# A change to a kernel

A Trainium2 kernel in Tile. Each change is traced through the code before it is run; then its result is given, and at the end why.

## The inputs

From the reference program:

~~~python
D_MODEL = 2048
BATCH = 1
SEQ = 512
DEPTH = 1
DEC_BATCH = 8
DEC_SEQ = 1
PAST_LEN = 4096
PAGE_SIZE = 128
HEAD_DIM = 64
D_MIX = D_MODEL
D_ATTN = D_MIX // 2
D_CONV = D_MIX - D_ATTN
N_HEADS = D_ATTN // HEAD_DIM
CONV_GROUPS = D_CONV // HEAD_DIM
CONV_WIDTH = 3
D_FF = 4 * D_MODEL
DILATED_CONFIGS = ((128, 1), (512, 4), (2048, 16))
ATTN_WINDOW = max(w for w, _ in DILATED_CONFIGS)
N_BUCKETS = 32
MAX_DISTANCE = 2048
Q_BLOCK = 128
EPS = 1e-6
ATTN_SCALE = HEAD_DIM ** -0.5
D_IN = 3 * D_ATTN + 3 * D_CONV
kernel_name = "hymba_dilated_swa_shortconv_decoder_step"
_drawn_inputs = setup_inputs
def setup_inputs(seed: int = 0) -> dict:
    key = jax.random.key(seed)
    ks = jax.random.split(key, 17)
    wb = min(ATTN_WINDOW, PAST_LEN)
    f32 = jnp.float32
    def nrm(k, shape, scale=1.0):
        return jax.random.normal(k, shape, f32) * scale
    return {
        "x_prompt": nrm(ks[0], (BATCH, SEQ, D_MODEL)),
        "x_sample": nrm(ks[1], (DEC_BATCH, DEC_SEQ, D_MODEL)),
        "state_attn_k": nrm(ks[2], (DEPTH, DEC_BATCH, wb, N_HEADS, HEAD_DIM)),
        "state_attn_v": nrm(ks[3], (DEPTH, DEC_BATCH, wb, N_HEADS, HEAD_DIM)),
        "state_conv": nrm(ks[4], (DEPTH, DEC_BATCH, CONV_WIDTH - 1, D_CONV)),
        "rel_bias": nrm(ks[5], (N_BUCKETS, N_HEADS), 0.5),
        "norm_mix": 1.0 + nrm(ks[6], (DEPTH, D_MODEL), 0.05),
        "w_in": nrm(ks[7], (DEPTH, D_MODEL, D_IN), D_MODEL ** -0.5),
        "q_norm": 1.0 + nrm(ks[8], (DEPTH, HEAD_DIM), 0.05),
        "k_norm": 1.0 + nrm(ks[9], (DEPTH, HEAD_DIM), 0.05),
        "conv_w": nrm(ks[10], (DEPTH, CONV_WIDTH, D_CONV), CONV_WIDTH ** -0.5),
        "attn_out_norm": 1.0 + nrm(ks[11], (DEPTH, D_ATTN), 0.05),
        "conv_out_norm": 1.0 + nrm(ks[12], (DEPTH, D_CONV), 0.05),
        "w_out": nrm(ks[13], (DEPTH, D_MIX, D_MODEL), D_MIX ** -0.5),
        "norm_mlp": 1.0 + nrm(ks[14], (DEPTH, D_MODEL), 0.05),
        "w_up": nrm(ks[15], (DEPTH, D_MODEL, D_FF), D_MODEL ** -0.5),
        "w_down": nrm(ks[16], (DEPTH, D_FF, D_MODEL), 0.8 * D_FF ** -0.5),
    }
def setup_inputs(seed=0):
    import zlib
    import numpy as np
    out = dict(_drawn_inputs(seed))
    spreads = {}
    factors = {}
    for name, (base, spread) in spreads.items():
        noise = np.random.default_rng([zlib.crc32(name.encode()), seed]).standard_normal(out[name].shape)
        drawn = base * np.exp(spread * noise) if base else spread * noise
        out[name] = __import__('jax').numpy.asarray(drawn.astype(out[name].dtype))
    for name, factor in factors.items():
        out[name] = (out[name] * factor).astype(out[name].dtype)
    return out
~~~

## The kernel

This version passes the check below.

~~~python
import math
from collections import deque
from functools import partial
from itertools import chain
from contextlib import ExitStack
import numpy as np
import concourse.bass as bass
import concourse.tile as tile
from concourse import mybir
from concourse._compat import with_exitstack
import concourse._compat as _compat
def _warn_once_fixed(msg, *args, **kwargs):
    kwargs.pop("level", None)
    pass
_compat.warn_once_per_call_stack = _warn_once_fixed
_compat.log.warn_once_per_call_stack = _warn_once_fixed
try:
    import concourse.bass as _b
    _b.log.warn_once_per_call_stack = _warn_once_fixed
except Exception:
    pass
F32 = mybir.dt.float32
F32R = mybir.dt.float32r
AF = mybir.ActivationFunctionType
OP = mybir.AluOpType
AX = mybir.AxisListType
D = 2048
SEQ = 512
NB = 8
TOK = SEQ + NB
HT = TOK // 2
H = 16
E = 64
DA = H * E
FF = 8192
WB = 2048
KT = D // 128
EPS = 1e-6
NEG = -1e30
N_BUCKETS = 32
CONFIGS = ((128, 1), (512, 4), (2048, 16))
LN_EXP_SET = 6
G0 = [128 - p for p in range(128)]
G1 = [512 - 4 * p for p in range(96)] + [0]
G2 = [2048 - 16 * p for p in range(96)]
GROUPS = ((1920, 1, 128), (1536, 4, 96), (0, 16, 96))
NP = (128, 97, 96)
GOFF = (0, 128, 225)
NKEY = 321
def _buckets(dist):
    n_exact = N_BUCKETS // 2
    dist = np.asarray(dist)
    large = n_exact + (np.log(np.maximum(dist, 1) / n_exact) / np.log(2048 / n_exact)
                       * (N_BUCKETS - n_exact)).astype(np.int32)
    large = np.minimum(large, N_BUCKETS - 1)
    return np.where(dist < n_exact, dist, large).astype(np.int32)
def _count(d):
    return sum(1 for w, s in CONFIGS if d >= 0 and d <= w and d % s == 0)
def _dist_constants(dists):
    oh = np.zeros((N_BUCKETS, len(dists)), np.float32)
    lc = np.full((len(dists),), NEG, np.float32)
    bk = _buckets(np.maximum(dists, 0))
    for i, d in enumerate(dists):
        n = _count(d)
        if n:
            oh[bk[i], i] = 1.0
            lc[i] = math.log(n)
    return oh, lc
@with_exitstack
def hymba_kernel(ctx, tc, xT, wi, wo, wu, wd, state_k, state_v, sconv, relb, relrep, ohp, lcp, ohd, lcd,
                 gains, qkg, convw, yT, okT, ovT, ocp, oks, ovs, ocs):
    nc = tc.nc
    V, S, P, T, SP = nc.vector, nc.scalar, nc.gpsimd, nc.tensor, nc.sync
    cst = ctx.enter_context(tc.tile_pool(name="cst", bufs=1))
    sl = ctx.enter_context(tc.tile_pool(name="sl", bufs=3))
    wk = ctx.enter_context(tc.tile_pool(name="wk", bufs=1))
    dr = ctx.enter_context(tc.tile_pool(name="dr", bufs=1, space=bass.MemoryType.DRAM))
    p1 = ctx.enter_context(tc.tile_pool(name="p1", bufs=2, space=bass.MemoryType.PSUM))
    p2_scope = ExitStack()
    p2 = p2_scope.enter_context(tc.tile_pool(name="p2", bufs=2, space=bass.MemoryType.PSUM))
    ctx.enter_context(tc.manual_schedule())
    S.add_instruction(mybir.InstLoadActFuncSet(name=nc.get_next_instruction_name(),
                                               act_func_set_id=LN_EXP_SET, ins=[], outs=[]))
    def wt(shape=(128, 2, HT), name="w"):
        return wk.tile(list(shape), F32, name=name, tag="w", bufs=16)
    def gt(shape, name="g"):
        return wk.tile(list(shape), F32, name=name, tag="g", bufs=4)
    def flat(t):
        return t.rearrange("p a b -> p (a b)")
    R0 = cst.tile([128, 2, 8, 2, HT], F32R, name="R0")
    R1 = cst.tile([128, 2, 8, 2, HT], F32R, name="R1")
    R2 = cst.tile([128, 2, 8, 2, HT], F32R, name="R2", tag="R2")
    R3 = cst.tile([128, 8, 2, HT], F32, name="R3", tag="R3")
    R0f, R1f, R2f = (r.rearrange("p a b c d -> p (a b c d)") for r in (R0, R1, R2))
    stream = []
    stream += [wi[0, 0], wi[8, 0], wi[0, 1], wi[8, 1]]
    for o in [t * 8 + j for j in range(8) for t in (0, 1, 2)][2:] + [t * 8 + j for j in range(8) for t in (3, 5, 4)]:
        stream += [wi[o, 0], wi[o, 1]]
    out_order = [k for i in range(8) for k in (i, i + 8)]
    stream += [wo[1, o] for o in range(16)] + [wo[0, o] for o in out_order]
    NS = len(stream)
    raws, his, los = {}, {}, {}
    pos = [0]
    LA = 2
    CL = (WB - 1) * DA // 16
    CC = CL // 23
    copies = [(src, dst, b, i) for b in range(NB) for src, dst in ((state_k, oks), (state_v, ovs)) for i in range(23)]
    copies = deque(copies)
    def copy_chunk():
        if copies:
            src, dst, b, i = copies.popleft()
            a = bass.AP(tensor=src.tensor, offset=src.offset + (b * WB + 1) * DA + i * CC, ap=[[CL, 16], [1, CC]])
            o = bass.AP(tensor=dst.tensor, offset=dst.offset + b * WB * DA + i * CC, ap=[[CL, 16], [1, CC]])
            SP.dma_start(o, a)
    def load(i):
        if i < NS and i not in raws:
            raws[i] = sl.tile([128, 8, 128], F32, name="raw", bufs=3)
            SP.dma_start(raws[i], stream[i])
    def split_part(i, h):
        S.activation(his[i][:, h], raws[i][:, h], AF.Copy)
        V.tensor_tensor(los[i][:, h], raws[i][:, h], his[i][:, h].bitcast(F32), OP.subtract)
    def split(i):
        if i < NS and i not in his:
            load(i)
            his[i] = sl.tile([128, 8, 128], F32R, name="whi")
            los[i] = sl.tile([128, 8, 128], F32R, name="wlo")
            split_part(i, slice(0, 8))
            del raws[i]
    def next_half():
        i = pos[0]
        pos[0] += 1
        split(i)
        split(i + 1)
        load(i + LA + 1)
        if i >= 12 and not 46 <= i < 96:
            copy_chunk()
            if i % 5 == 0:
                copy_chunk()
        return his.pop(i), los.pop(i)
    bg, bgn = deque(), deque()
    done = {"scores": 0}
    def advance(q):
        while q:
            try:
                next(q[0])
                return
            except StopIteration:
                q.popleft()
    def step():
        for e in bgn:
            e[0] -= 1
        if bgn and bgn[0][0] < 0 and done["scores"] >= bgn[0][1]:
            try:
                next(bgn[0][2])
            except StopIteration:
                bgn.popleft()
        advance(bg)
    def drain():
        while bg or bgn:
            step()
    def wait(n):
        for _ in range(n):
            yield
    def mm():
        return p1.tile([128, 2, 512], F32, name="mm", bufs=2)
    def wtile():
        return p2.tile([128, 512], F32, name="pw", bufs=2)
    def stile():
        return p2.tile([128, 512], F32, name="pS", bufs=2)
    def block(ps, wh, wl, k, xh, xl, start, stop, bgs=True):
        for n, (a, b) in enumerate(((wh, xh), (wh, xl), (wl, xh))):
            for t in range(2):
                T.matmul(ps[t][:, :HT] if isinstance(ps, tuple) else ps[:, t, :HT], a[:, k, :], b[:, t, :],
                         start=start and n == 0, stop=stop and n == 2)
                if bgs and (n, t) in ((1, 0), (2, 1)):
                    step()
        if bgs and k == 3:
            split(pos[0] + 1)
    g_all = cst.tile([128, 3, KT], F32, name="g_all")
    S.dma_start(g_all, gains)
    xt = {}
    def load_x(k):
        xt[k] = wt(name="xt")
        SP.dma_start(xt[k], xT[:, k])
    relt = cst.tile([32, H], F32, name="relt")
    S.dma_start(relt, relb)
    oh = gt([32, 640], name="oh")
    S.dma_start(oh, ohp)
    lc = gt([H, 640], name="lc")
    S.dma_start(lc, lcp)
    load_x(0)
    for i in range(2):
        raws[i] = sl.tile([128, 8, 128], F32, name="raw", bufs=3)
    for h in range(2):
        for i in range(2):
            SP.dma_start(raws[i][:, 4 * h:4 * h + 4], stream[i][:, 4 * h:4 * h + 4])
        load_x(1 + 2 * h)
        load_x(2 + 2 * h)
    load_x(5)
    load(2)
    load_x(6)
    load_x(7)
    qkgt = cst.tile([128, 2], F32, name="qkgt")
    cwt = cst.tile([128, 3, 8], F32, name="cwt")
    sct = cst.tile([128, 8, 2, NB], F32, name="sct")
    ident = cst.tile([128, 128], F32, name="ident")
    P.memset(ident, 1.0)
    P.affine_select(ident, ident, pattern=[[-1, 128]], compare_op=OP.is_equal, fill=0.0, base=0,
                    channel_multiplier=1)
    bd = cst.tile([128, 128], F32R, name="bd")
    V.memset(bd.bitcast(F32), 0.0)
    V.memset(bd[0:64, 0:64].bitcast(F32), 1.0 / E)
    V.memset(bd[64:128, 64:128].bitcast(F32), 1.0 / E)
    ones_d = cst.tile([128, 128], F32, name="ones_d")
    V.memset(ones_d, 1.0 / D)
    st = wtile()
    for _ in range(6):
        T.matmul(st[:, :128], ones_d, ones_d, start=True, stop=True)
    ones_a = cst.tile([128, 128], F32, name="ones_a")
    V.memset(ones_a, 1.0 / DA)
    sel = cst.tile([128, 64], F32, name="sel")
    V.memset(sel, 0.0)
    V.memset(sel[:, 31:32], 1.0)
    epst = cst.tile([128, 1], F32, name="epst")
    V.memset(epst, EPS)
    def rsqrt(out, st, tmp):
        S.activation(tmp, st, AF.Ln, bias=epst)
        S.activation(tmp, tmp, AF.Exp, scale=-0.5)
        V.scalar_tensor_tensor(out, st, EPS, tmp, op0=OP.add, op1=OP.mult)
        V.scalar_tensor_tensor(out, out, -0.5, tmp, op0=OP.mult, op1=OP.mult)
        V.scalar_tensor_tensor(out, out, 1.5, tmp, op0=OP.add, op1=OP.mult)
    def rstd_gen(out, accs, ones, lead=0):
        yield from wait(lead)
        for t in range(2):
            st = wtile()
            for i, acc in enumerate(accs):
                T.matmul(st[:, :HT], ones, acc[:, t, :], start=i == 0, stop=i == len(accs) - 1)
            tmp = wk.tile([128, HT], F32, name="h", bufs=4)
            rsqrt(out[:, t, :], st[:, :HT], tmp)
            yield
    def split_act(hi, lo, src, g):
        S.activation(hi, src, AF.Copy, scale=g)
        V.scalar_tensor_tensor(lo, src, g, hi.bitcast(F32), op0=OP.mult, op1=OP.subtract)
    def xg(k):
        r = R0 if k < 8 else R1
        return r[:, 0, k % 8], r[:, 1, k % 8]
    accs = [wt(name="acc") for _ in range(2)]
    ps0 = [mm(), mm()]
    def x_tile(k):
        if k + 8 < KT:
            load_x(k + 8)
        x = xt.pop(k)
        hi, lo = xg(k)
        split_act(hi, lo, x, g_all[:, 0, k:k + 1])
        acc = accs[k % 2]
        sq = acc if k < 2 else wt(name="sq")
        if k < 2:
            P.tensor_tensor(sq, x, x, OP.mult)
        else:
            S.activation(sq, x, AF.Square)
            V.tensor_tensor(acc, acc, sq, OP.add)
    scr_rr = dr.tile([H, 640], F32, name="scr_rr")
    scr_T = dr.tile([128, 8, 2, 512], F32, name="scr_T")
    scr_qkv = dr.tile([NB, 3, DA], F32, name="scr_qkv")
    in_scr = set()
    def toeplitz(j):
        in_scr.add(j)
        SP.dma_start(scr_T[:, j].rearrange("p h c -> h p c"),
                     bass.AP(tensor=scr_rr.tensor, offset=scr_rr.offset + 2 * j * 640 + 127,
                             ap=[[640, 2], [-1, 128], [1, 512]]))
    def load_T(j):
        assert j in in_scr
        TB[j] = gt([128, 2, 512], name="T")
        SP.dma_start(TB[j], scr_T[:, j])
    rr = gt([H, 640], name="rr")
    def bias_rows(t):
        st = wtile()
        T.matmul(st[:H, :320], relt, oh[:, t * 320:(t + 1) * 320], start=True, stop=True)
        V.tensor_tensor(rr[:, t * 320:(t + 1) * 320], st[:H, :320], lc[:, t * 320:(t + 1) * 320], OP.add)
    rstd = wt(name="rstd")
    for i in range(2):
        his[i] = sl.tile([128, 8, 128], F32R, name="whi")
        los[i] = sl.tile([128, 8, 128], F32R, name="wlo")
    his[3], los[3] = (R2f[:, i * 1024:(i + 1) * 1024].rearrange("p (k n) -> p k n", k=8) for i in range(2))
    x_tile(0)
    for i in range(2):
        split_part(i, slice(0, 4))
    x_tile(1)
    for k in range(KT):
        if k + 2 < KT:
            x_tile(k + 2)
        if k == 0:
            for i in range(2):
                split_part(i, slice(4, 8))
                del raws[i]
            load(3)
        elif k == 3:
            split(2)
            load(4)
            for t_, src in ((qkgt, qkg), (cwt, convw), (sct, sconv)):
                SP.dma_start(t_, src)
        elif k == 5:
            split_part(3, slice(0, 8))
            del raws[3]
            load(5)
            load(6)
        elif k in (7, 8):
            bias_rows(k - 7)
        elif k == 9:
            split(4)
            load(7)
        elif k == 11:
            SP.dma_start(scr_rr, rr)
        elif k == 12:
            split(5)
            toeplitz(0)
            toeplitz(1)
        hi, lo = xg(k)
        for i in range(2):
            wi_ = i + (2 if k >= 8 else 0)
            block(ps0[i], his[wi_], los[wi_], k % 8, hi, lo, k == 0, k == KT - 1, bgs=False)
    for _ in rstd_gen(rstd, accs, ones_d):
        pass
    for i in range(4):
        del his[i], los[i]
    pos[0] = 4
    V.tensor_scalar(qkgt[:, 0:1], qkgt[:, 0:1], E ** -0.5, None, op0=OP.mult)
    qh, ql, kh, kl = (R2f[:, i * TOK:(i + 1) * TOK] for i in range(4))
    pth = R2f[:, 2080:2080 + 2048].rearrange("p (s t) -> p s t", s=4)
    ptl = R2f[:, 4128:4128 + 2048].rearrange("p (s t) -> p s t", s=4)
    vv = R2f[:, 6176:6176 + 1024].rearrange("p (h s c e) -> p h s c e", h=2, s=4, c=2)
    def late(j, tb):
        if tb < 2 and j < 7:
            return flat(R3[:, 7])[:, 128 * tb:128 * tb + 256]
        if tb == 2 and j < 6:
            return flat(R3[:, 6])
        return wt((128, 512), name="lg")
    RAW, TB = {}, {}
    def norm_gen(j, raw, sq, gain, hi, lo, k_out):
        for t in range(2):
            st = wtile()
            for i in range(2):
                T.matmul(st[:, :HT], bd, sq[i][:, t, :], start=i == 0, stop=i == 1)
            yield from wait(3)
            r0 = wk.tile([128, HT], F32, name="h", bufs=4)
            S.activation(r0, st[:, :HT], AF.Ln, bias=epst)
            S.activation(r0, r0, AF.Exp, scale=-0.5)
            t1 = wk.tile([128, HT], F32, name="h", bufs=4)
            V.scalar_tensor_tensor(t1, st[:, :HT], EPS, r0, op0=OP.add, op1=OP.mult)
            V.scalar_tensor_tensor(raw[:, t, :], raw[:, t, :], gain, r0, op0=OP.mult, op1=OP.mult)
            V.scalar_tensor_tensor(t1, t1, -0.5, r0, op0=OP.mult, op1=OP.mult)
            V.scalar_tensor_tensor(raw[:, t, :], t1, 1.5, raw[:, t, :], op0=OP.add, op1=OP.mult)
            yield from wait(3)
        S.activation(hi, flat(raw), AF.Copy)
        V.tensor_tensor(lo, flat(raw), hi.bitcast(F32), OP.subtract)
        if k_out is not None:
            SP.dma_start(k_out, flat(raw)[:, :SEQ])
        done["norm", j] = done.get(("norm", j), 0) + 1
    def attn_gen(j):
        while done.get(("norm", j)) != 2:
            yield
        if j not in TB:
            load_T(j)
        yield from wait(1 if j else 10)
        st = wtile()
        for i in range(3):
            T.transpose(st[:NB, i * 128:(i + 1) * 128], flat(RAW[i, j])[:, SEQ:], ident)
        yield from wait(3)
        stg = wt((NB, 3, 128), name="stg")
        S.activation(stg.rearrange("p a b -> p (a b)"), st[:NB, :384], AF.Copy)
        SP.dma_start(scr_qkv[:, :, j * 128:(j + 1) * 128], stg)
        st = wtile()
        for s in range(4):
            T.transpose(st[:, s * 128:(s + 1) * 128], flat(RAW[2, j])[:, s * 128:(s + 1) * 128], ident)
        yield from wait(3)
        sv = st.rearrange("p (s h e) -> p h s e", s=4, h=2)
        S.activation(vv[:, :, :, 0], sv, AF.Copy)
        V.tensor_tensor(vv[:, :, :, 1], sv, vv[:, :, :, 0].bitcast(F32), OP.subtract)
        yield
        pt = {}
        def products(tbs):
            ss = [stile() for _ in range(2)]
            out, c = {}, 0
            for tb in tbs:
                w = (tb + 1) * 128
                q = slice(tb * 128, (tb + 1) * 128)
                for n, (a, b) in enumerate(((qh, kh), (qh, kl), (ql, kh))):
                    for hp in range(2):
                        r = slice(hp * E, (hp + 1) * E)
                        T.matmul(ss[hp][:, c:c + w], a[r, q], b[r, :w], start=n == 0, stop=n == 2,
                                 skip_group_check=True)
                        out[tb, hp] = ss[hp][:, c:c + w]
                c += w
            return out
        def score(hp, tb, s):
            w = (tb + 1) * 128
            lg = late(j, tb) if hp else wt((128, 512), name="lg")
            sm = wk.tile([128, 4], F32, name="sm", bufs=8)
            V.tensor_tensor_reduce(out=lg[:, :w], in0=s[:, :w], in1=TB[j][:, hp, 512 - w:], scale=1.0, scalar=-3e38,
                                   op0=OP.add, op1=OP.max, accum_out=sm[:, 0:1])
            V.tensor_scalar(sm[:, 1:2], sm[:, 0:1], -1.0, None, op0=OP.mult)
            S.activation(lg[:, :w], lg[:, :w], AF.Exp, bias=sm[:, 1:2], accum_out=sm[:, 2:3])
            pt[hp, tb] = lg, sm
        def norm_p(hp, tb):
            w = (tb + 1) * 128
            lg, sm = pt[hp, tb]
            V.reciprocal(sm[:, 3:4], sm[:, 2:3])
            V.tensor_scalar(lg[:, :w], lg[:, :w], sm[:, 3:4], None, op0=OP.mult)
        def trans(hp, tb):
            lg, sm = pt.pop((hp, tb))
            st = stile() if (hp, tb) in ((0, 3), (1, 0)) else wtile()
            for s in range(tb + 1):
                T.transpose(st[:, s * 128:(s + 1) * 128], lg[:, s * 128:(s + 1) * 128], ident)
            sv = st.rearrange("p (s t) -> p s t", s=4)[:, :tb + 1]
            q = slice(tb * 128, (tb + 1) * 128)
            S.activation(pth[:, :tb + 1, q], sv, AF.Copy)
            V.tensor_tensor(ptl[:, :tb + 1, q], sv, pth[:, :tb + 1, q].bitcast(F32), OP.subtract)
        def pv(hp):
            st = stile()
            for s in range(4):
                for n, b in enumerate((pth, ptl)):
                    T.matmul(st[:, s * 128:], vv[:, hp, s].rearrange("p c e -> p (c e)"), b[:, s, s * 128:],
                             start=s == 0 and n == 0, stop=s == 3 and n == 1, skip_group_check=True)
                yield
            r = slice(hp * E, (hp + 1) * E)
            o = flat(R3[:, j])[r, :SEQ]
            S.activation(o, st[:E, :], AF.Copy)
            V.tensor_tensor(o, st[E:, :], o, OP.add)
            yield
        for tb in range(4):
            if tb != 1:
                ss = products((0, 1) if tb == 0 else (tb,))
            for hp in range(2):
                score(hp, tb, ss[tb, hp])
            yield from wait(4)
            if tb == 3:
                done["scores"] = j + 1
            for hp in range(2):
                norm_p(hp, tb)
            yield from wait(4)
            if tb:
                trans(0, tb - 1)
            yield from wait(3)
        if j < 6:
            toeplitz(j + 2)
        trans(0, 3)
        yield from wait(5)
        yield from pv(0)
        for tb in range(4):
            trans(1, tb)
            yield from wait(4)
        yield from wait(2)
        yield from pv(1)
    def ev_qkv(t, j, ps):
        raw = wt(name="raw")
        RAW[t, j] = raw
        if isinstance(ps, tuple):
            for h in range(2):
                V.tensor_tensor(raw[:, h], ps[h][:, :HT], rstd[:, h], OP.mult)
        else:
            V.tensor_tensor(raw, ps[:, :, :HT], rstd, OP.mult)
        if t == 1 and j:
            load_T(j)
        if t < 2:
            sh, sl_ = (wk.tile([128, 2, HT], F32R, name="sq", tag=g_, bufs=n_) for g_, n_ in (("w", 16), ("g", 4)))
            S.activation(sh, raw, AF.Square)
            sq = wt(name="tmp")
            P.tensor_tensor(sq, raw, raw, OP.mult)
            P.tensor_tensor(sl_, sq, sh.bitcast(F32), OP.subtract)
            hi, lo = (qh, ql) if t == 0 else (kh, kl)
            bgn.append([24 if j else 30, j, norm_gen(j, raw, (sh, sl_), qkgt[:, t:t + 1], hi, lo, okT[:, j] if t else None)])
        else:
            SP.dma_start(ovT[:, j], flat(raw)[:, :SEQ])
            bg.append(attn_gen(j))
    def proj(ev, ps=None):
        ps = ps or mm()
        for h in range(2):
            wh, wl = next_half()
            for k in range(8):
                hi, lo = xg(8 * h + k)
                block(ps, wh, wl, k, hi, lo, h == 0 and k == 0, h == 1 and k == 7)
        ev(ps)
    ev_qkv(0, 0, ps0[0])
    ev_qkv(1, 0, ps0[1])
    for j in range(8):
        for t in range(3):
            if j or t == 2:
                proj(lambda ps: ev_qkv(t, j, ps), None if j else (stile(), wtile()))
    def dec_gen():
        yield from wait(20)
        new_k, new_v = scr_qkv[:, 1], scr_qkv[:, 2]
        for src, dst in ((new_k, oks), (new_v, ovs)):
            SP.dma_start(bass.AP(tensor=dst.tensor, offset=dst.offset + (WB - 1) * DA, ap=[[WB * DA, NB], [1, DA]]), src)
        tiles = {}
        def load_q(b):
            for i in range(2):
                tiles["q", b, i] = wt((128, 8, E), name="qb")
                SP.dma_start(tiles["q", b, i].rearrange("p h e -> p (h e)"),
                             bass.AP(tensor=scr_qkv.tensor, offset=scr_qkv.offset + b * 3 * DA + i * 512,
                                     ap=[[0, 128], [1, 512]]))
        def load_kv(src, new, kind, b, g):
            r0, dr_, n = GROUPS[g]
            t = gt([128, H, E], name="kv")
            tiles[kind, b, g] = t
            f = t.rearrange("p h e -> p (h e)")
            SP.dma_start(f[:n], bass.AP(tensor=src.tensor, offset=src.offset + (b * WB + r0) * DA,
                                        ap=[[dr_ * DA, n], [1, DA]]))
            if g == 1:
                SP.dma_start(f[96:97], new[b:b + 1])
        sc = wt((128, 3, 128), name="sc")
        items = [(b, g) for b in range(NB) for g in range(3)]
        def pre(n):
            if n < len(items):
                b, g = items[n]
                if g == 0:
                    load_q(b)
                load_kv(state_k, new_k, "k", b, g)
        pre(0)
        pre(1)
        yield from wait(12)
        for n in range(len(items) + 1):
            if n < len(items):
                b, g = items[n]
                t = tiles["k", b, g]
                for i in range(2):
                    V.tensor_tensor(t[:NP[g], 8 * i:8 * i + 8], t[:NP[g], 8 * i:8 * i + 8],
                                    tiles["q", b, i][:NP[g]], OP.mult)
            yield from wait(8)
            if n:
                b, g = items[n - 1]
                t = tiles.pop(("k", b, g))
                V.tensor_reduce(sc[:NP[g], g, b * H:(b + 1) * H], t[:NP[g]], axis=AX.X, op=OP.add)
            pre(n + 2)
            yield from wait(3)
        yield from wait(12)
        st = wtile()
        for g in range(3):
            T.transpose(st[:, GOFF[g]:GOFF[g] + NP[g]], sc[:NP[g], g, :], ident[:NP[g], :NP[g]])
        oh = gt([32, NKEY], name="oh")
        SP.dma_start(oh, ohd)
        lc = wt((128, NKEY), name="lc")
        SP.dma_start(lc, lcd)
        rp = wt((32, 128), name="rp")
        SP.dma_start(rp, relrep)
        yield from wait(12)
        sb = stile()
        T.matmul(sb[:, :NKEY], rp, oh, start=True, stop=True)
        yield from wait(2)
        V.tensor_tensor(lc, sb[:, :NKEY], lc, OP.add)
        sm = wk.tile([128, 4], F32, name="sm", bufs=8)
        lg = wt((128, NKEY), name="lg")
        V.tensor_tensor_reduce(out=lg, in0=st[:, :NKEY], in1=lc, scale=1.0, scalar=-3e38,
                               op0=OP.add, op1=OP.max, accum_out=sm[:, 0:1])
        V.tensor_scalar(sm[:, 1:2], sm[:, 0:1], -1.0, None, op0=OP.mult)
        S.activation(lg, lg, AF.Exp, bias=sm[:, 1:2], accum_out=sm[:, 2:3])
        yield from wait(2)
        yield from wait(2)
        V.reciprocal(sm[:, 3:4], sm[:, 2:3])
        V.tensor_scalar(lg, lg, sm[:, 3:4], None, op0=OP.mult)
        yield from wait(9)
        st = wtile()
        for g in range(3):
            T.transpose(st[:NP[g], g * 128:(g + 1) * 128], lg[:, GOFF[g]:GOFF[g] + NP[g]], ident)
        pT = wt((128, 3, 128), name="pT")
        yield from wait(2)
        for g in range(3):
            S.activation(pT[:NP[g], g, :], st[:NP[g], g * 128:(g + 1) * 128], AF.Copy)
        loaded = set()
        def prev(n):
            if n < len(items) and n not in loaded:
                loaded.add(n)
                load_kv(state_v, new_v, "v", *items[n])
        od = wtile()
        prev(0)
        prev(1)
        yield from wait(12)
        for n in range(len(items) + 1):
            if n < len(items):
                b, g = items[n]
                t = tiles["v", b, g]
                w = pT[:NP[g], g, b * H:(b + 1) * H]
                V.tensor_tensor(t[:NP[g]], t[:NP[g]], w[:, :, None].to_broadcast([NP[g], H, E]), OP.mult)
            yield from wait(6)
            if n and items[n - 1][1]:
                b, g = items[n - 1]
                a = tiles["v", b, 0]
                V.tensor_tensor(a[:NP[g]], a[:NP[g]], tiles.pop(("v", b, g))[:NP[g]], OP.add)
                if g == 2:
                    a = tiles.pop(("v", b, 0)).rearrange("p h e -> p (h e)")
                    yield from wait(10 if b < NB - 1 else 14)
                    for c in range(4):
                        T.matmul(od[32 * c:32 * c + 32, :256], sel[:, 31 - b:63 - b], a[:, 256 * c:256 * c + 256],
                                 start=b == 0, stop=b == NB - 1, skip_group_check=True)
                    prev(n + 2)
            prev(n + 2)
            yield from wait(3)
        os = wt((128, 256), name="os")
        S.activation(os, od[:, :256], AF.Copy)
        yield from wait(4)
        st = wtile()
        for f in range(2):
            T.transpose(st[:, f * 128:(f + 1) * 128], os[:, f * 128:(f + 1) * 128], ident)
        yield from wait(2)
        for f in range(2):
            S.activation(R3.rearrange("p (c f) a b -> p f c (a b)", f=2)[:, f, :, SEQ:],
                         st[:, f * 128:(f + 1) * 128].rearrange("p (c b) -> p c b", c=4)[:, :, :NB], AF.Copy)
    cp_o = cst.tile([128, 8, 2], F32, name="cp_o")
    cs_o = cst.tile([128, 8, 2, NB], F32, name="cs_o")
    CV = {}
    def ev_conv(t, j, ps):
        if t == 0:
            CV["v"] = wt(name="vc")
            V.tensor_tensor(CV["v"], ps[:, :, :HT], rstd, OP.mult)
        elif t == 1:
            gc = wt(name="gc")
            V.tensor_tensor(gc, ps[:, :, :HT], rstd, OP.mult)
            up = wt((128, TOK + 2), name="up")
            P.memset(up[:, 0:2], 0.0)
            V.tensor_tensor(up[:, 2:], flat(gc), flat(CV.pop("v")), OP.mult)
            y = wt(name="y")
            yf = flat(y)
            V.tensor_scalar(yf, up[:, 2:], cwt[:, 2, j:j + 1], None, op0=OP.mult)
            for i in (1, 0):
                V.scalar_tensor_tensor(yf[:, :SEQ], up[:, i:i + SEQ], cwt[:, i, j:j + 1], yf[:, :SEQ],
                                       op0=OP.mult, op1=OP.add)
                V.scalar_tensor_tensor(yf[:, SEQ:], sct[:, j, i, :], cwt[:, i, j:j + 1], yf[:, SEQ:],
                                       op0=OP.mult, op1=OP.add)
            P.tensor_copy(cp_o[:, j, :], up[:, SEQ:SEQ + 2])
            P.tensor_copy(cs_o[:, j, 0, :], sct[:, j, 1, :])
            P.tensor_copy(cs_o[:, j, 1, :], up[:, SEQ + 2:])
            CV["y"] = y
        else:
            c = wt(name="c")
            V.tensor_tensor(c, ps[:, :, :HT], rstd, OP.mult)
            V.tensor_tensor(c, c, CV.pop("y"), OP.mult)
            split_act(R2[:, 0, j], R2[:, 1, j], c, g_all[:, 1, 8 + j:9 + j])
            if j == 0:
                CV["acc"] = wt(name="acc_c")
                S.activation(CV["acc"], c, AF.Square)
            else:
                sq = wt(name="sq")
                S.activation(sq, c, AF.Square)
                V.tensor_tensor(CV["acc"], CV["acc"], sq, OP.add)
    bg.append(dec_gen())
    for j in range(8):
        for t in range(3):
            proj(lambda ps: ev_conv(t, j, ps))
    drain()
    S.dma_start(ocp, cp_o)
    S.dma_start(ocs, cs_o)
    X1 = {k: (gt([128, 2, 2, HT], name="x1") if k % 2 == 0 else None) for k in range(8)}
    def x1(k):
        return X1[k - k % 2][:, k % 2] if k < 8 else R3[:, k - 8]
    rstd_c = wt(name="rstd_c")
    rstd_a = wt(name="rstd_a")
    def o_gen():
        acc = wt(name="acc_a")
        for k in range(8):
            sq = wt(name="sq") if k else acc
            S.activation(sq, R3[:, k], AF.Square)
            if k:
                V.tensor_tensor(acc, acc, sq, OP.add)
            yield from wait(4)
        yield from rstd_gen(rstd_a, [acc], ones_a, 8)
        for k in range(8):
            V.tensor_tensor(R3[:, k], R3[:, k], rstd_a, OP.mult)
            split_act(R0[:, 0, k], R0[:, 1, k], R3[:, k], g_all[:, 1, k:k + 1])
            yield from wait(14)
    bg.append(rstd_gen(rstd_c, [CV["acc"]], ones_a, 11))
    bg.append(o_gen())
    for o in range(16):
        xr = wt(name="xr")
        SP.dma_start(xr, xT[:, o])
        ps = mm()
        wh, wl = next_half()
        for k in range(8):
            block(ps, wh, wl, k, R2[:, 0, k], R2[:, 1, k], k == 0, k == 7)
        tmp = wt(name="tmp")
        V.tensor_tensor(tmp, ps[:, :, :HT], rstd_c, OP.mult)
        if o == 15:
            drain()
        V.tensor_tensor(x1(o), tmp, xr, OP.add)
    OPS = ("B11", "T1", "T2", "B21", "T3", "B22", "T4")
    scr_x1 = dr.tile([128, KT, 2, HT], F32, name="scr_x1")
    scr_a = dr.tile([128, 8, 7, 4, HT], F32, name="scr_a")
    def slot(flat_ap, n, kts):
        size = 2 * kts * HT
        v = flat_ap[:, n * size:(n + 1) * size].rearrange("p (h k n) -> p h k n", h=2, k=kts)
        return v[:, 0], v[:, 1]
    def split2(hi, lo, src, eng=V):
        S.activation(hi, src, AF.Copy)
        eng.tensor_tensor(lo, src, hi.bitcast(F32), OP.subtract)
    XO = {"B11": slot(R1f, 0, 8), "T1": slot(R1f, 1, 8), "T2": slot(R2f, 0, 8), "B21": slot(R2f, 1, 8),
          "T3": slot(R0f, 0, 8), "B22": slot(R0f, 1, 8)}
    groups = []
    for i in range(32):
        groups.append(("up", i, 0, {(o, h): wu[2 * i + o, h] for o in range(2) for h in range(2)}))
    for c in range(8):
        for g in range(4):
            groups.append(("down", c, g, {(o, h): wd[c, g, o, h].rearrange("p r k n -> p (r k) n")
                                          for o in range(2) for h in range(2)}))
    NG = len(groups)
    Q = {}
    ADDED = (0, 1, 2, 3, 31, 32, 33)
    def q_load(gi, o, h):
        if gi >= NG:
            return
        src = groups[gi][3][o, h]
        if o == 0:
            t = sl.tile([128, 8, 128], F32, name="raw", bufs=3)
            Q[gi, o, h] = t
            SP.dma_start(t, src)
        elif gi < 2:
            Q[gi, o, h] = [wt((128, 4, 128), name="rw") for _ in range(2)]
            for i in range(2):
                SP.dma_start(Q[gi, o, h][i], src[:, 4 * i:4 * i + 4])
        else:
            t = gt([128, 8, 128], name="rg")
            Q[gi, o, h] = t
            SP.dma_start(t, src)
        if (o, h) == (1, 0) and gi in ADDED:
            a22 = groups[gi][3][1, 1]
            if gi < 2:
                for i in range(2):
                    P.dma_start(Q[gi, o, h][i], a22[:, 4 * i:4 * i + 4], accum_op=OP.add)
            else:
                P.dma_start(t, a22, accum_op=OP.add)
    def pieces(*qs):
        if any(isinstance(q, list) for q in qs):
            for i in range(2):
                yield tuple(q[i] if isinstance(q, list) else q[:, 4 * i:4 * i + 4] for q in qs)
        else:
            yield qs
    def q_sum(gi, i):
        out, a, b, op = SUMS[i]
        if gi < NG and not (i == 1 and gi in ADDED):
            for o_, a_, b_ in pieces(Q[gi, *out], Q[gi, *a], Q[gi, *b]):
                V.tensor_tensor(o_, a_, b_, op)
    SUMS = {1: ((1, 0), (1, 0), (1, 1), OP.add),
            2: ((0, 0), (1, 0), (0, 0), OP.subtract),
            3: ((1, 0), (1, 1), (0, 0), OP.subtract),
            4: ((0, 0), (0, 1), (0, 0), OP.subtract)}
    AQ = ((0, 0), (1, 0), (0, 0), (0, 1), (1, 0), (0, 0), (1, 1))
    WHL = {}
    def q_split_gen(n, halves=False):
        gi, pi = divmod(n, 7)
        if gi >= NG:
            return
        hi = sl.tile([128, 8, 128], F32R, name="whi")
        lo = sl.tile([128, 8, 128], F32R, name="wlo")
        WHL[n] = hi, lo
        ops = list(pieces(hi, lo, Q[gi, *AQ[pi]]))
        if halves:
            for h_, l_, q_ in ops:
                S.activation(h_, q_, AF.Copy)
            yield
            for h_, l_, q_ in ops:
                V.tensor_tensor(l_, q_, h_.bitcast(F32), OP.subtract)
        else:
            for o_ in ops:
                split2(*o_)
            yield
    def q_split(n):
        next(q_split_gen(n), None)
    def q_prep(n):
        gi, pi = divmod(n, 7)
        if pi == 0:
            for o, h in ((1, 0), (1, 1), (0, 0)):
                q_load(gi + 1, o, h)
        if pi == 4:
            q_load(gi + 1, 0, 1)
        if n:
            q_split(n + 2)
        if pi == 3:
            q_sum(gi + 1, 1)
        elif pi == 5:
            q_sum(gi + 1, 2)
        elif pi == 0:
            q_sum(gi, 3)
        elif pi == 1:
            q_sum(gi, 4)
    acc2 = wt(name="acc2")
    def pair_a(i):
        xa = x1(i)
        V.tensor_tensor(xa[:, 1], xa[:, 1], xa[:, 0], OP.subtract)
        yield
        split2(XO["B11"][0][:, i], XO["B11"][1][:, i], xa[:, 0])
        yield
        split2(XO["T1"][0][:, i], XO["T1"][1][:, i], xa[:, 1])
        yield
    def pair_b(i):
        xa, xb = x1(i), x1(i + 8)
        V.tensor_tensor(xa[:, 1], xb[:, 1], xa[:, 1], OP.subtract)
        yield
        split2(XO["T2"][0][:, i], XO["T2"][1][:, i], xa[:, 1])
        yield
        split2(XO["B21"][0][:, i], XO["B21"][1][:, i], xb[:, 0])
        V.tensor_tensor(xa[:, 0], xa[:, 1], xa[:, 0], OP.subtract)
        V.tensor_tensor(xa[:, 1], xb[:, 0], xa[:, 1], OP.subtract)
        yield
    def square_gen(n, x1t):
        sq = wt(name="sq") if n else acc2
        S.activation(sq, x1t, AF.Square)
        if n:
            V.tensor_tensor(acc2, acc2, sq, OP.add)
        yield
    def out_done(n, o, ps):
        late = q_split_gen(2, True) if n == 15 else iter(())
        next(late, None)
        x1t = wt(name="x1t")
        V.tensor_tensor(x1t, ps[:, :, :HT], x1(o), OP.add)
        SP.dma_start(scr_x1[:, o], x1t)
        S.activation(x1(o), x1t, AF.Copy, scale=g_all[:, 2, o:o + 1])
        next(late, None)
        bg.append(chain(wait(2), pair_b(o - 8) if n % 2 else pair_a(o)))
        if n >= 14:
            drain()
        if n == 15:
            bg.append(late_gen())
            bg.append(chain(wait(24), square_gen(n, x1t)))
        else:
            next(square_gen(n, x1t), None)
    for n, o in enumerate(out_order):
        ps = mm()
        wh, wl = next_half()
        if n == 11:
            for q in ((1, 0), (1, 1), (0, 0)):
                q_load(0, *q)
        elif n == 13:
            q_sum(0, 1)
            q_load(0, 0, 1)
        elif n == 14:
            q_split(0)
            q_sum(0, 2)
        elif n == 15:
            q_split(1)
        for k in range(8):
            block(ps, wh, wl, k, R0[:, 0, k], R0[:, 1, k], k == 0, k == 7)
        if n < 15:
            out_done(n, o, ps)
    last_ps = ps
    p2_scope.close()
    p3 = ctx.enter_context(tc.tile_pool(name="p3", bufs=2, space=bass.MemoryType.PSUM))
    def late_gen():
        xs = [X1[2 * i] for i in range(4)]
        for i in range(4):
            split2(XO["T3"][0][:, 2 * i:2 * i + 2], XO["T3"][1][:, 2 * i:2 * i + 2], xs[i][:, :, 0])
            yield from wait(5)
        for i in range(2):
            split2(XO["B22"][0][:, 4 * i:4 * i + 4], XO["B22"][1][:, 4 * i:4 * i + 4], R3[:, 4 * i:4 * i + 4, 1])
            yield from wait(10)
        t4 = cst.tile([128, 2, 8, HT], F32R, name="T4x", tag="R3")
        XO["T4"] = t4[:, 0], t4[:, 1]
        for i in range(4):
            split2(t4[:, 0, 2 * i:2 * i + 2], t4[:, 1, 2 * i:2 * i + 2], xs[i][:, :, 1])
            yield from wait(5)
    DO, free_slots = {}, deque()
    dslots = [slot(r, n, 4) for r in (R1f, R0f) for n in range(4)]
    RA = {}
    KEPT = ("B11", "B21", "T3", "B22")
    def a_load(c, names=OPS):
        RA.setdefault(c, {})
        if c and "B11" in names:
            t = cst.tile([128, 4, 4, HT], F32, name="ra", tag="R3")
            RA[c].update({name: [(0, 4, t[:, i])] for i, name in enumerate(KEPT)})
        for name in names:
            if name not in RA[c]:
                RA[c][name] = [(k, k + 2, wt((128, 2, HT), name="ra")) for k in (0, 2)]
            for k0, k1, v in RA[c][name]:
                SP.dma_start(v, scr_a[:, c, OPS.index(name), k0:k1])
    def put(c, name, src):
        s_ = free_slots.popleft()
        DO[c, name] = s_
        for k0, k1, v in src:
            if isinstance(s_, list):
                for i in range(2):
                    v_ = v if k1 - k0 == 2 else v[:, 2 * i:2 * i + 2]
                    if k0 <= 2 * i < k1:
                        split2(s_[0][i], s_[1][i], v_)
            else:
                split2(s_[0][:, k0:k1], s_[1][:, k0:k1], v)
    def op_gen(c):
        for i, name in enumerate(OPS):
            put(c, name, RA[c].pop(name))
            if c == 0:
                a_load(c, OPS[i + 3:i + 4])
            yield
    def op_view(s_):
        if isinstance(s_, list):
            return tuple((lambda kt, h=h: s_[h][kt // 2][:, kt % 2, :]) for h in range(2))
        return tuple((lambda kt, h=h: s_[h][:, kt, :]) for h in range(2))
    def product(n, ps, x, kts):
        wh, wl = WHL.pop(n)
        for k in range(8):
            r, kt = divmod(k, kts)
            for m, (a, b) in enumerate(((wh, x[0]), (wh, x[1]), (wl, x[0]))):
                T.matmul(ps[:, r, :HT], a[:, k, :], b(kt),
                         start=n % 7 in ((0, 1, 3) if kts == 8 else (0, 1)) and kt == 0 and m == 0,
                         stop=kt == kts - 1 and m == 2, skip_group_check=True)
                if m:
                    step()
    FIRST = 3
    rstd2 = wt(name="rstd2")
    relu, todo, A12 = deque(), deque(), {}
    def out_a(k, names, src):
        i = [OPS.index(name) for name in names]
        SP.dma_start(scr_a[:, k // 8, i[0]:i[-1] + 1:max(1, i[-1] - i[0]), k % 4], src)
    def square_out(t, k, n, late=False):
        if late:
            V.scalar_tensor_tensor(t, t, 0.0, rstd2, op0=OP.max, op1=OP.mult)
            relu.append(partial(square_out, t, k, n))
            return
        S.activation(t, t, AF.Square)
        if k % 8 < 4:
            A12[k] = t
            out_a(k, ("B11",), t[:, 0:1])
            todo.append((n + 7, partial(sum_t1, t, k)))
        else:
            out_a(k, ("B21", "B22"), t)
            if k >= 60:
                n += 14
            a = A12.pop(k - 4)
            t2 = wt(name="t2")
            todo.append((n + 1, partial(sum_t2, t2, a, t)))
            todo.append((n + 1, partial(sum_t3, a, t, k)))
            todo.append((n + 1, partial(sum_t4, t2, t, k)))
    def sum_t1(a, k):
        V.tensor_tensor(a[:, 0], a[:, 1], a[:, 0], OP.subtract)
        out_a(k, ("T1",), a[:, 0:1])
    def sum_t2(t2, a, b):
        V.tensor_tensor(t2[:, 0], b[:, 1], a[:, 0], OP.subtract)
    def sum_t3(a, b, k):
        V.tensor_tensor(a[:, 1], b[:, 1], a[:, 1], OP.subtract)
        out_a(k, ("T3",), a[:, 1:2])
    def sum_t4(t2, b, k):
        V.tensor_tensor(t2[:, 1], b[:, 0], t2[:, 0], OP.subtract)
        out_a(k, ("T2", "T4"), t2)
    acc = None
    gens = {}
    y_last = yT[:, KT - 4:].rearrange("p (r o) t n -> p r o t n", o=2)
    ACCT = (3, 10, 17, 24)
    LOADS = ((0, 3), (0, 6), (1, 2), (1, 5), (2, 1), (2, 4), (3, 0))
    for n in range(7 * NG):
        gi, pi = divmod(n, 7)
        kind, c, g, _ = groups[gi]
        if pi == 0:
            pa, pb = (p1, p3) if gi % 2 == 0 else (p3, p1)
            nm = {p1: "mm", p3: "mn"}
            A_ = pa.tile([128, 2, 512], F32, name=nm[pa], bufs=2)
            if kind == "up":
                cs = [wt(name="cs") for _ in range(2)]
        elif pi == 1:
            D_ = pb.tile([128, 2, 512], F32, name=nm[pb], bufs=2)
        elif pi == 3 and kind == "up":
            C_ = pa.tile([128, 2, 512], F32, name=nm[pa], bufs=2)
        ps = {0: A_, 1: None if pi < 1 else D_, 3: None if pi < 3 else C_}[{0: 0, 1: 1, 2: 0, 3: 3, 4: 0, 5: 1, 6: 0}[pi]]
        q_prep(n)
        if not 30 <= gi <= 32 and (n % 3 != 2 or 4 <= gi <= 10):
            copy_chunk()
        product(n, ps, op_view(XO[OPS[pi]] if kind == "up" else DO[c, OPS[pi]]), 8 if kind == "up" else 4)
        if kind == "up":
            v = ps[:, 0, :HT]
            if pi == 0:
                S.activation(cs[0][:, 0], v, AF.Copy)
                if gi == 0:
                    out_done(15, 15, last_ps)
            elif pi == 1:
                S.activation(cs[1][:, 1], v, AF.Copy)
            elif pi == 2:
                S.activation(cs[0][:, 1], v, AF.Copy)
            elif pi == 3:
                V.tensor_tensor(cs[0][:, 0], v, cs[0][:, 0], OP.add)
            elif pi == 4:
                V.tensor_tensor(cs[1][:, 1], v, cs[1][:, 1], OP.add)
            elif pi == 5:
                V.tensor_tensor(cs[0][:, 1], v, cs[0][:, 1], OP.add)
            else:
                S.activation(cs[1][:, 0], v, AF.Copy)
            if relu:
                relu.popleft()()
            if pi >= 5:
                t = cs[pi - 5]
                k = 2 * c + pi - 5
                if gi < FIRST:
                    todo.append((7 * FIRST - 2, partial(square_out, t, k, 7 * FIRST, True)))
                else:
                    V.scalar_tensor_tensor(t, t, 0.0, rstd2, op0=OP.max, op1=OP.mult)
                    relu.append(partial(square_out, t, k, n))
            if gi == 2 and pi == 4:
                st = p3.tile([128, 2, 512], F32, name="mn", bufs=2)
                for t in range(2):
                    T.matmul(st[:, t, :HT], ones_d, acc2[:, t, :], start=True, stop=True)
                for t in range(2):
                    rsqrt(rstd2[:, t], st[:, t, :HT], wk.tile([128, HT], F32, name="h", bufs=4))
        else:
            av = acc[:, 4 * g:4 * g + 4].rearrange("p (r o) t n -> p r o t n", o=2)
            o, t = ((0, 0), (1, 1), (0, 1), (0, 0), (1, 1), (0, 1), (1, 0))[pi]
            dst, v = av[:, :, o, t, :], ps[:, :, :HT]
            if pi == 0:
                C_ = pa.tile([128, 2, 512], F32, name=nm[pa], bufs=2)
                S.activation(C_[:, :, :HT], v, AF.Copy)
            if pi == 0:
                if relu:
                    relu.popleft()()
            else:
                for r in range(2) if n == 7 * NG - 1 else [slice(0, 2)]:
                    V.tensor_tensor(dst[:, r], v[:, r], dst[:, r], OP.add)
                    if gi == NG - 1 and pi > 2:
                        SP.dma_start(y_last[:, r, o, t], dst[:, r])
            if c == 7 and g < 3 and pi >= 5:
                for k in (4 * g + pi - 5, 4 * g + pi - 3):
                    SP.dma_start(yT[:, k], acc[:, k])
        if n == 31 * 7 + 3:
            acc = cst.tile([128, KT, 2, HT], F32, name="yacc", tag="R2")
        if n - 31 * 7 in ACCT:
            k = 4 * ACCT.index(n - 31 * 7)
            SP.dma_start(acc[:, k:k + 4], scr_x1[:, k:k + 4])
        for _ in range(2):
            if todo and todo[0][0] <= n and (_ == 0 or len(todo) > 6):
                todo.popleft()[1]()
        if kind == "up" and gi == 31:
            if pi < 2:
                free_slots.extend(dslots[2 * pi:2 * pi + 2])
            elif pi in (4, 5):
                free_slots.extend(dslots[2 * pi - 4:2 * pi - 2])
            if pi == 0:
                gens[0] = op_gen(0)
            if pi % 2 == 0:
                next(gens[0])
        elif kind == "down":
            if g == 3:
                free_slots.append(DO.pop((c, OPS[pi])))
            if gi == 32 and pi in (0, 2, 3):
                next(gens[0])
            if c == 0 and (g, pi) in ((0, 0), (1, 0)):
                free_slots.append([[wk.tile([128, 2, HT], F32R, name="wo", tag="w", bufs=16)
                                    for _ in range(2)] for _ in range(2)])
            if c and g == 0 and pi in (1, 4):
                next(gens[c])
            if c < 7:
                if (g, pi) in LOADS:
                    a_load(c + 1, (OPS[LOADS.index((g, pi))],))
                if g == 1 and pi == 0:
                    gens[c + 1] = op_gen(c + 1)
                if (g, pi) in ((1, 1), (1, 5), (2, 3), (3, 0), (3, 4)):
                    next(gens[c + 1])
        if gi == 30 and pi == 3:
            a_load(0, OPS[:3])
    while copies:
        copy_chunk()
def kernel(x_prompt, x_sample, state_attn_k, state_attn_v, state_conv, rel_bias,
           norm_mix, w_in, q_norm, k_norm, conv_w, attn_out_norm, conv_out_norm,
           w_out, norm_mlp, w_up, w_down):
    import concourse.bacc as _bacc
    import concourse.tile as _tile
    from concourse import mybir as _mybir
    from concourse.bass_utils import run_bass_kernel_spmd as _run
    A = lambda a: np.asarray(a)
    C = np.ascontiguousarray
    def cols(v):
        return A(v).reshape(-1, 128).T
    oh_p, lc_p = _dist_constants([511 - i for i in range(640)])
    oh_d, lc_d = _dist_constants(G0 + G1 + G2)
    x = np.concatenate([A(x_prompt).reshape(SEQ, D), A(x_sample).reshape(NB, D)], 0)
    rel = A(rel_bias)
    ins = {
        "xT": x.T.reshape(KT, 128, 2, HT).transpose(1, 0, 2, 3),
        "wi": A(w_in).reshape(2, 8, 128, 48, 128).transpose(3, 0, 2, 1, 4),
        "wo": A(w_out).reshape(2, 8, 128, 16, 128).transpose(0, 3, 2, 1, 4),
        "wu": A(w_up).reshape(2, 8, 128, 64, 128).transpose(3, 0, 2, 1, 4),
        "wd": A(w_down).reshape(8, 2, 4, 128, 4, 2, 2, 128).transpose(0, 4, 6, 1, 3, 5, 2, 7),
        "state_k": A(state_attn_k).reshape(NB, WB, DA),
        "state_v": A(state_attn_v).reshape(NB, WB, DA),
        "sconv": A(state_conv).reshape(NB, 2, 8, 128).transpose(3, 2, 1, 0),
        "relb": rel,
        "relrep": np.tile(rel, (1, NB)),
        "ohp": oh_p,
        "lcp": np.tile(lc_p, (H, 1)),
        "ohd": oh_d,
        "lcd": np.tile(lc_d, (128, 1)),
        "gains": np.stack([cols(norm_mix), np.concatenate([cols(attn_out_norm), cols(conv_out_norm)], 1),
                           cols(norm_mlp)], 1),
        "qkg": np.stack([np.tile(A(q_norm).reshape(E), 2), np.tile(A(k_norm).reshape(E), 2)], 1),
        "convw": A(conv_w).reshape(3, 8, 128).transpose(2, 0, 1),
    }
    outs = {
        "yT": (128, KT, 2, HT),
        "okT": (128, 8, SEQ),
        "ovT": (128, 8, SEQ),
        "ocp": (128, 8, 2),
        "oks": (NB, WB, DA),
        "ovs": (NB, WB, DA),
        "ocs": (128, 8, 2, NB),
    }
    nc = _bacc.Bacc("TRN2", target_bir_lowering=False, num_devices=1)
    arrays, args = {}, []
    for name, a in ins.items():
        a = C(a)
        arrays[name] = a
        args.append(nc.dram_tensor(name, a.shape, _mybir.dt.from_np(a.dtype), kind="ExternalInput").ap())
    for name, shape in outs.items():
        args.append(nc.dram_tensor(name, shape, _mybir.dt.float32, kind="ExternalOutput").ap())
    with _tile.TileContext(nc) as tc:
        hymba_kernel(tc, *args)
    r = _run(nc, [arrays], core_ids=[0]).results[0]
    y = r["yT"].reshape(128, KT, TOK).transpose(2, 1, 0).reshape(TOK, D)
    tok = lambda a: C(a.transpose(2, 1, 0).reshape(1, 1, SEQ, H, E))
    return (C(y[:SEQ]).reshape(1, SEQ, D), C(y[SEQ:]).reshape(NB, 1, D), tok(r["okT"]), tok(r["ovT"]),
            C(r["ocp"].transpose(2, 1, 0)).reshape(1, 1, 2, DA),
            r["oks"].reshape(1, NB, WB, H, E), r["ovs"].reshape(1, NB, WB, H, E),
            C(r["ocs"].transpose(3, 2, 1, 0)).reshape(1, NB, 2, DA))
~~~

## The check

Each version is built for the chip and then run in the instruction-level simulator with its race detector on. The run must end, and the outputs must be finite and agree with the reference within bounds. A version can fail by a data race, a semaphore race, a deadlock, NaN or inf, wrong values, a read of memory that it has not written, or a refusal by the build. The simulator fills memory that was never written with NaN and refuses most reads of bytes that still belong to an earlier tile. Tile gives a tile its slot at its first write; tiles of one tag take their slots in the order in which the code first writes them, while other ready work may be reordered; a deadlock over slots is found when the kernel is built.

## Change 1, to the kernel above

~~~diff
--- before.py
+++ after.py
@@ -731,7 +731,20 @@
                 yield tuple(q[i] if isinstance(q, list) else q[:, 4 * i:4 * i + 4] for q in qs)
         else:
             yield qs
+    FS = {}
+    def first_sums(i):
+        if i == 2:
+            t, a, b = gt([128, 8, 128], name="rg"), Q[0, 1, 0], Q[0, 0, 0]
+        else:
+            t, a, b = gt([128, 8, 128], name="rg"), Q[0, 1, 1], FS[2]
+        FS[i] = t
+        for o_, a_, b_ in pieces(t, a, b):
+            V.tensor_tensor(o_, a_, b_, OP.subtract)
     def q_sum(gi, i):
+        if gi == 0:
+            if i == 4:
+                V.tensor_tensor(Q[0, 0, 0], Q[0, 0, 1], FS[2], OP.subtract)
+            return
         out, a, b, op = SUMS[i]
         if gi < NG and not (i == 1 and gi in ADDED):
             for o_, a_, b_ in pieces(Q[gi, *out], Q[gi, *a], Q[gi, *b]):
@@ -749,7 +762,7 @@
         hi = sl.tile([128, 8, 128], F32R, name="whi")
         lo = sl.tile([128, 8, 128], F32R, name="wlo")
         WHL[n] = hi, lo
-        ops = list(pieces(hi, lo, Q[gi, *AQ[pi]]))
+        ops = list(pieces(hi, lo, FS.pop(n) if n in FS else Q[gi, *AQ[pi]]))
         if halves:
             for h_, l_, q_ in ops:
                 S.activation(h_, q_, AF.Copy)
@@ -777,7 +790,7 @@
             q_sum(gi + 1, 2)
         elif pi == 0:
             q_sum(gi, 3)
-        elif pi == 1:
+        elif pi == 1 and gi:
             q_sum(gi, 4)
     acc2 = wt(name="acc2")
     def pair_a(i):
@@ -823,17 +836,19 @@
     for n, o in enumerate(out_order):
         ps = mm()
         wh, wl = next_half()
-        if n == 11:
+        if n == 10:
             for q in ((1, 0), (1, 1), (0, 0)):
                 q_load(0, *q)
+        elif n == 12:
+            q_load(0, 0, 1)
         elif n == 13:
-            q_sum(0, 1)
-            q_load(0, 0, 1)
+            first_sums(2)
+            first_sums(4)
         elif n == 14:
             q_split(0)
-            q_sum(0, 2)
         elif n == 15:
             q_split(1)
+            q_sum(0, 4)
         for k in range(8):
             block(ps, wh, wl, k, R0[:, 0, k], R0[:, 1, k], k == 0, k == 7)
         if n < 15:
~~~

### Trace

1. The diff, in its order.
   - New dict `FS` and `first_sums(i)`. Each call makes `gt([128, 8, 128], name="rg")`, so tag "g" with bufs=4, and writes it with VectorE subtracts from `Q[0, ...]`.
   - `q_sum` returns early for gi == 0, except i == 4, which writes `Q[0, 0, 0]` from `Q[0, 0, 1]` and `FS[2]`.
   - `q_split_gen` takes `FS.pop(n)` when n is in `FS`.
   - `q_prep` skips `q_sum(gi, 4)` at pi 1 for gi 0.
   - In the `out_order` loop, the first q_loads move from n=11 to n=10 and `q_load(0, 0, 1)` from 13 to 12. `first_sums(2)` and `first_sums(4)` run at 13, and `q_sum(0, 4)` at 15.

2. Algebra of the new sums. The old group 0 ran sum 1 skipped (gi in `ADDED`), sum 2: Q00 = Q10 - Q00, sum 3: Q10 = Q11 - Q00, sum 4: Q00 = Q01 - Q00. `AQ` reads these at pi 2 (Q00), pi 4 (Q10) and pi 5 (Q00). Now FS[2] = Q10 - Q00 serves n=2, FS[4] = Q11 - FS[2] serves n=4, and Q00 = Q01 - FS[2] serves n=5. The values match, and pi 0 still reads original Q00 in `q_split(0)` at n=14, before `q_sum(0, 4)` at 15 overwrites it. pi 1 reads Q10 with the accumulated Q11, which the sums no longer overwrite. pi 3 reads Q01 and pi 6 reads Q11, both untouched.

3. Is `FS[2]` popped before `q_sum(0, 4)` reads it? `q_split_gen(2, True)` is created in `out_done(15)`, called after product 0, later than the n=15 iteration, and the generator body runs at its first `next`. The key 2 is still present at n=15. The pop of 4 comes at `q_prep(2)` through `q_split(4)`. `q_prep(0)` calls `q_sum(0, 3)`, which returns. No KeyError arises. For gi 0, `q_sum(0, 1)` is no longer called, and it was skipped before.

4. Shapes in `pieces`. `Q[0, 1, 0]` and `Q[0, 1, 1]` are lists of two [128, 4, 128] tiles. In `pieces(t, a, b)`, t and b are sliced 4*i:4*i+4 to match. In `q_sum(0, 4)` all three operands are whole [128, 8, 128] tiles. All are fp32 in SBUF on VectorE and start at partition 0, so the two-input quadrant warning is not met.

5. Raw slots, bufs=3. The stream has 96 + 32 = 128 halves, so trip n takes i = 112 + n. At n=10, i=122: `load(125)` runs, 123 was split in trip 9, and raws 124 and 125 are live, so `Q[0,0,0]` is the third. The k==3 split of trip 10 frees 124, and `load(126)` takes its slot at n=11; trip 11 frees 125. At n=12, `load(127)` leaves 126, 127 and Q00 live. `q_load(0, 0, 1)` then needs a fourth and its DMA stands on the SP queue until 126 is split at k==3 of trip 12. That split is on ScalarE and VectorE, whose input DMA was issued earlier on SP. With allocation from free slots this resolves as a delay; the tag "raw" does not close a cycle.

6. Now the "g" slots at n=13. Who holds them? `X1 = {k: (gt([128, 2, 2, HT], name="x1") if k % 2 == 0 else None) for k in range(8)}` makes four tiles under tag "g" with `bufs=4`. They are first written in the `wo[1]` loop by `V.tensor_tensor(x1(o), tmp, xr, OP.add)`: o=0 writes `X1[0]`, o=2 `X1[2]`, o=4 `X1[4]`, o=6 `X1[6]`. Earlier g tiles (TB, kv, oh, lc, rr, sl_) must all have been released to give these slots, so the whole tag belongs to X1 from o=6 on.

7. When do they leave? `x1(o)` is read in `out_done` for o up to 7 (n=14) and in `pair_a`/`pair_b`. `late_gen` sets `xs = [X1[2 * i] for i in range(4)]`, reads `xs[i][:, :, 0]` for T3 and later `xs[i][:, :, 1]` for T4. So every one of the four tiles has its last access in `late_gen`. That generator enters bg only in `out_done(15, 15, last_ps)`, after product 0 of group 0. Can it start earlier? No: `out_done` is called inside the loop only `if n < 15`.

8. The passing order respects this: for gi < 2 `q_load` uses `wt(...)` halves for o == 1, and the first `gt([128, 8, 128], name="rg")` is for group 2, called from `q_prep(7)`. Each up product gives 16 steps, so late_gen, with 20 + 20 + 20 waits plus queued work, has been walked within the seven products of group 0. The first rg write therefore follows the last X1 read.

9. After the change, trip n=13 emits `V.tensor_tensor(o_, a_, b_, OP.subtract)` into `FS[2]`, the tile's first write, which asks for a g slot. Is any X1 tile dead then? `X1[0]`: o=0 and its pair with o=8 are done (n=0 and 1), but the T3 and T4 reads are still ahead. The same holds for `X1[2]`, `X1[4]` and `X1[6]`; `X1[6]` is moreover read at n=14 for o=7. None is dead. `FS[4]` asks for a second slot in the same trip.

10. Can later reads get past the blocked write? `with ... tc.manual_schedule()` is in force, and the release of X1[0] needs `split2`'s VectorE subtract `lo = src - hi` from `late_gen`. That instruction is behind the `FS[2]` write on VectorE, whose queue is strict FIFO in the Trainium skill's TensorE page on queue depths. T3 lies in `R0f`, the operand storage that trips 13 to 15 still read through `R0[:, 0, k]`, and late_gen's T4 reads need `pair_b` results from trip 15. Those in turn need `out_done(14)`, `out_done(15)` and VectorE work that stands after the FS write. The write waits for a release that waits for instructions behind it: a cycle.

11. Could this show as a stale read instead? A tile only gets its slot at first write once a slot is free, so no overwrite of X1 occurs; the allocation itself cannot proceed. The size is not the reason either: [128, 8, 128] is 4096 bytes per partition against 4160 for X1's 1040 floats, so the slot would fit.

12. Weighing. Values, shapes, operand legality and raw slots trace clean. The g tag is exhausted by four X1 tiles, whose last accesses come after the write that wants the fifth, in the order that `tc.manual_schedule()` fixes on VectorE. The forecast is a deadlock over slots, found at build, at `first_sums(2)` in trip 13.

Verdict before the run: it deadlocks (chance of passing: 3 in 100).

### Result

The version deadlocked.

~~~text
DeadlockException: Deadlock detected!
Tile rg_9923 (needed by I-9924, InstTensorTensor from kernel.py::742) is waiting for a slot of tag 'g' of pool 'wk' (bufs=4); all of that tag's slots are held by x1_7948, x1_7949, x1_7950, x1_7951.
If the tiles on a line above must be live at the same time, raise bufs= for their tag or give some of them another tag.
  line 1118, in kernel: with _tile.TileContext(nc) as tc:
~~~

## Trying a fix

Steps 6, 7, 9 and 10 found this: `rg_9923`, wanted by the subtract I-9924, is `FS[2]` from `first_sums(2)` in trip 13, and `x1_7948` to `x1_7951` are the four X1 tiles that hold all of tag 'g' (bufs=4) until `late_gen`. `FS[4]` repeats the slip. Both sums need slots outside 'g', as halves under "w".

~~~diff
--- before.py
+++ after.py
@@ -734,8 +734,9 @@
     FS = {}
     def first_sums(i):
+        t = [wt((128, 4, 128), name="rw") for _ in range(2)]
         if i == 2:
-            t, a, b = gt([128, 8, 128], name="rg"), Q[0, 1, 0], Q[0, 0, 0]
+            a, b = Q[0, 1, 0], Q[0, 0, 0]
         else:
-            t, a, b = gt([128, 8, 128], name="rg"), Q[0, 1, 1], FS[2]
+            a, b = Q[0, 1, 1], FS[2]
         FS[i] = t
         for o_, a_, b_ in pieces(t, a, b):
@@ -744,5 +745,6 @@
         if gi == 0:
             if i == 4:
-                V.tensor_tensor(Q[0, 0, 0], Q[0, 0, 1], FS[2], OP.subtract)
+                for o_, a_, b_ in pieces(Q[0, 0, 0], Q[0, 0, 1], FS[2]):
+                    V.tensor_tensor(o_, a_, b_, OP.subtract)
             return
         out, a, b, op = SUMS[i]
~~~

No X1 slot is asked for any more. Each half takes 2048 of a "w" slot's 2080 bytes. After trip 15, "w" keeps `acc2`, two halves of Q11, four sum halves and four group 1 halves: 11 of 16. One `cs`, two `x1t` and two `sq` tiles make 16 at most, and the short-lived ones free themselves. Q10's halves die at `q_split(1)`. `pieces` handles the mixed shapes. A miscount of "w", or the late fourth "raw" tile, is the remaining risk. Chance of passing: 88 in 100.

The patched version passed the check.

The run confirms that both sums fit under "w" and that the fourth "raw" load at n == 12 closes no cycle; the count of 16 was not measured, and the patched version was not run on a chip. The slot size given before the run is off: the largest "w" tile is `up`, with `TOK + 2` = 522 floats, so a slot holds at least 2088 bytes and not 2080, and the halves still fit. The patch cures the fault: the early sums, their trips and the earlier loads all stay. It gives up only four "w" slots for a while. No other place needs mending.

## Why change 1 failed

The rule comes from the check's description: a tile takes its slot at its first write, so when all slots of the tag are held, the accesses that release one must be able to go ahead without that write. Here they cannot: the VectorE subtracts of `late_gen` stand behind the `FS[2]` write on the same engine. The load of `Q[0, 0, 1]` at n == 12 also stands before the split of 126 in the code, but it waits on SP while ScalarE and VectorE go on to that split, so its slot comes free. In the passing kernel these lines were protected because the sums of group 0 went in place, into tiles already held, and the first `rg` tile was written from `q_prep(7)`, after the last reads of the X1 tiles.

On a chip. The build stops while the instructions are being ordered, so no program exists and nothing reaches a chip.

The trace in hindsight. The forecast was right. Steps 6 to 9 decided it: four g tiles, last read in `late_gen`, against a write in trip 13.

Step 10 claims too much in one sentence: "late_gen's T4 reads need `pair_b` results from trip 15". That holds only for the T4 read of `X1[6]`. `out_done(15, 15, last_ps)` runs after product 0, and of the X1 tiles' data that `pair_b(7)` changes only `x1(7)`, inside `X1[6]`; the T4 reads of `X1[0]`, `X1[2]` and `X1[4]` take none of its results. The cycle stands without that sentence.

The raw count in step 5 recounts correctly (126, 127 and `Q[0, 0, 0]` live at n == 12). The patched version keeps those loads where change 1 put them and passed, which bears out that the wait resolves. It also keeps the algebra of step 2, and its outputs agreed with the reference.

To carry over. When a change gives an early step a new tile under a shared tag, list the tiles holding that tag's slots at its first write and find each one's last access, including those in generators queued later. If no slot is free, ask whether at least one holder's remaining accesses can all run without that write: they cannot if one of them needs its result or must follow it on the same engine.
